# A change to a kernel

A Trainium2 kernel in raw Bass. Each change is traced through the code before it is run; then its result is given, and at the end why.

## The inputs

From the reference program:

~~~python
D_MODEL = 2048
BATCH = 1
SEQ = 512
DEPTH = 1
D_MIX = D_MODEL
POOL_WIDTH = D_MIX // 2
SSM_WIDTH = D_MIX - POOL_WIDTH
POOL_WINDOWS = (2, 4, 8, 16)
N_POOL_GROUPS = len(POOL_WINDOWS)
POOL_GROUP = POOL_WIDTH // N_POOL_GROUPS
SSM_GROUP = 16
N_SSM_GROUPS = SSM_WIDTH // SSM_GROUP
SSM_STATE = 64
PLE_DIM = 256
EPS = 1e-6
DT_MIN = 1e-3
DT_MAX = 1e-1
A_RE_MAX = -1e-4
HEAD_DIM = 128
N_HEADS_TOTAL = D_MODEL // HEAD_DIM
N_HEADS_A = N_HEADS_TOTAL // 2
N_HEADS_B = N_HEADS_TOTAL - N_HEADS_A
DIFF_QK_DIM = HEAD_DIM // 2
WIDTH_A = N_HEADS_A * HEAD_DIM
WIDTH_B = N_HEADS_B * HEAD_DIM
MIX_WIDTH = WIDTH_A + WIDTH_B
IN_PROJ_WIDTH = 3 * WIDTH_A + 3 * WIDTH_B
DILATED_PATTERNS = ((128, 1), (512, 4), (2048, 16))
D_FF = -(-8 * D_MODEL // (3 * 256)) * 256
ROPE_THETA = 10000.0
RMS_EPS = 1e-6
Q_BLOCK = 128
_drawn_inputs = setup_inputs
def setup_inputs(seed=0):
    out = dict(first_inputs(seed))
    for name, value in second_inputs(seed + 1).items():
        if name != "x":
            out[name + "_2"] = value
    return out
def setup_inputs(seed=0):
    import zlib
    import numpy as np
    out = dict(_drawn_inputs(seed))
    spreads = {}
    factors = {'norm_gain': 5.49,
     'pool_scale': 8.0,
     'a_re': 64.0,
     'a_im': 41.984,
     'log_dt': 42.064,
     'b_re': 59.024,
     'b_im': 59.128,
     'c_re': 59.432,
     'c_im': 58.4,
     'final_gain': 2.741,
     'g_pre_attn_2': 3.83,
     'g_out_a_2': 22.126,
     'lambda_k1_2': 4.821,
     'lambda_q2_2': 64.0,
     'lambda_k2_2': 64.0,
     'g_subln_b_2': 24.564,
     'g_post_attn_2': 10.019,
     'g_pre_ffn_2': 2.985,
     'g_post_ffn_2': 11.849,
     'w_ple_gate': 2.99}
    for name, (base, spread) in spreads.items():
        noise = np.random.default_rng([zlib.crc32(name.encode()), seed]).standard_normal(out[name].shape)
        drawn = base * np.exp(spread * noise) if base else spread * noise
        out[name] = __import__('jax').numpy.asarray(drawn.astype(out[name].dtype))
    for name, factor in factors.items():
        out[name] = (out[name] * factor).astype(out[name].dtype)
    return out
~~~

## The kernel

This version passes the check below. Parts that the changes do not touch are left out, as marked.

~~~python
import concourse.bass as bass
from concourse import mybir
from contextlib import ExitStack
import numpy as np
FP32 = mybir.dt.float32
FP32R = mybir.dt.float32r
I32 = mybir.dt.int32
ALU = mybir.AluOpType
ACT = mybir.ActivationFunctionType
AX = mybir.AxisListType
P = 128
S = 512
D = 2048
DT = D // P
TILES = 16
EPS = 1e-6
N_HEADS = 16
SSM_GROUPS, SSM_C, SSM_N = 64, 16, 64
MIX_TILES = 8
FF_TILES = 44
FF_CHUNK = 4
FF_CHUNKS = FF_TILES // FF_CHUNK
U_IN, U_GLU = 0, 32
U_OUT = U_GLU + 8
U_PLE = U_OUT + DT
U_PG = U_PLE + 2
U_QKV = U_PG + DT
U_OUT2 = U_QKV + 3 * N_HEADS
U_FFN = U_OUT2 + DT
FFN_UNITS = 2 * FF_CHUNK + 4
UNITS = U_FFN + FF_CHUNKS * FFN_UNITS
O_IN, O_GLU = 0, 32
O_OUT = O_GLU + 16
O_PLE = O_OUT + DT
O_PG = O_PLE + DT
O_QKV = O_PG + DT
O_OUT2 = O_QKV + 3 * N_HEADS
O_FFN = O_OUT2 + DT
FFN_OUTS = 2 * FF_CHUNK + DT
READ0 = 4
N_IN = 32
SPILL0 = MIX_TILES
SPILLS = N_IN - SPILL0
X_IN, X_GLU = 0, DT
X_OUT = X_GLU + MIX_TILES
X_PLE = X_OUT + DT
X_PG = X_PLE + 2
X_QKV = X_PG + DT
X_OUT2 = X_QKV + DT
X_FFN = X_OUT2 + DT
X_HID = X_FFN + DT
ADA_W = 1024
ADA_SLOTS = 4
ADA_PARTS = [(0, 56, 0), (0, 56, 1), (56, 80, 0), (56, 80, 1), (80, 96, 0), (80, 96, 1)]
# ... lines 55 to 61 stand in the diff
V_G1, V_GF, V_GPRE, V_GPOST, V_GPF, V_GPOF = (i * DT for i in range(6))
V_PS = 6 * DT
V_DS = V_PS + MIX_TILES
V_GOA = V_DS + MIX_TILES
V_GSB = V_GOA + 1
V_BADA = V_GSB + 1
V_W = V_BADA + 6 * DT
C_ID, C_ONE = 0, P
C_INVA, C_INVB, C_SGA, C_SGB, C_PAR, C_HALF, C_EPS, C_HPI = 256, 257, 258, 259, 260, 262, 263, 264
C_RC = 265
C_IOTA = C_RC + 64
C_MAGIC = C_IOTA + 64
C_TURN = C_MAGIC + 2
C_W = C_TURN + 1
CQ = 8
NCH = S // CQ
BG = 8
POW = CQ + 1
MAGIC = 12582912.0
TWO_PI = 6.283185307179586
PI_IN = 3.1415925
PI2_HI = 6.28125
PI2_MID = 2029.0 / 2 ** 20
PI2_LO = TWO_PI - PI2_HI - PI2_MID
LAMBDA_INIT = 0.2
BLK = [0, P, 3 * P, 6 * P]
NEG = -1.0e30
X_LOADS = [(0, 2), (2, 4), (4, 8), (8, 12), (12, 16)]
STORES = [(0, 4), (4, 8), (8, 12), (12, 14), (14, 16)]
TURN_BANK = [2, 3, 5, 6]
def scan_batch(n):
    if n == 29:
        return 7
    return (n - 9) // 3 if 9 <= n <= 27 and n % 3 == 0 else None
def build(nc, w_units, w_ada, c_row, x_t, p_t, vec_d, con_d, mask_d, ssm_par, ssm_bc, w_pool_d,
          lam_d, pos_d, out_d, x2_d, x3_d, u_d, spill_d, rope_d):
    base = (nc.sbuf_base + 31) // 32 * 32
    def at(name, off, shape, dt=FP32):
        return nc.alloc_sbuf_tensor_at(name, shape, dt, offset=base + off)
    K = 1024
    RAW = at("RAW", 0, [P, 2, TILES * P])
    WH = at("WH", 16 * K, [P, 2, TILES * P], FP32R)
    WL = at("WL", 32 * K, [P, 2, TILES * P], FP32R)
    X0 = 66 * K
    XH = at("XH", X0, [P, DT, S], FP32R)
    XL = at("XL", X0 + 32 * K, [P, DT, S], FP32R)
    B0 = X0 + 64 * K
    XV = at("XV", B0, [P, DT, S])
    SQ1 = at("SQ1", B0 + 32 * K, [P, DT, S])
    PROJ = at("PROJ", B0, [P, 2 * DT, S])
    RES = at("RES", B0, [P, DT, S])
    BB = at("BB", B0 + 32 * K, [P, DT, S])
    T0 = B0 + 64 * K
    CON = at("CON", T0, [P, C_W])
    VEC = at("VEC", T0 + 1728, [P, V_W])
    MOD = at("MOD", T0 + 2656, [P, 6 * DT])
    SIG = at("SIG", T0 + 3040, [P, 2, S])
    TMP = at("TMP", T0 + 7136, [P, S])
    SM1 = at("SM1", T0 + 9184, [P, 128])
    RSTD = at("RSTD", T0 + 9696, [P, S])
    MODH = at("MODH", T0 + 13792, [P, 6 * DT])
    assert base + T0 + 14176 <= nc.sbuf_usable_end
    CB = at("CB", 48 * K, [P, ADA_W])
    ACCB, PROD = at("ACCB", 48 * K, [P, S]), at("PROD", 50 * K, [P, S])
    ACCC = at("ACCC", 64 * K, [P, S])
    ADA = [at(f"ADA{i}", off, [P, ADA_W]) for i, off in enumerate((52 * K, 56 * K, 60 * K, T0 + 9696))]
    GF2, RC, GCOL, GATE = SM1[:, 24:40], SM1[:, 48:56], SM1[:, 64:80], SM1[:, 80:96]
    SPARE, EPS2 = SM1[:, 100:101], SM1[:, 101:102]
    AE = SM1[:, 104:108]
    G2 = GF2
    IDENT = CON[:, C_ID:C_ID + P]
    ONES = CON[:, C_ONE:C_ONE + P]
    WPOOL = at("WPOOL", X0 + 16 * K, [P, 4, 2, 256])
    PL = at("PL", X0 + 24 * K, [P, 4, S])
    PA = at("PA", X0 + 48 * K, [P, 2, 16 + S])
    PB = at("PB", X0 + 48 * K + 4224, [P, 2, 16 + S])
    PC = at("PC", X0 + 48 * K + 8448, [P, 2, 16])
# ... lines 139 to 196 left out
    with ExitStack() as ctx:
# ... lines 198 to 243 left out
        def _(sp):
# ... lines 245 to 264 left out
            def loads(first, end):
                with sp.Fori(first, end) as i:
# ... lines 267 to 302 left out
        def _(gp):
# ... lines 304 to 313 left out
            def ada_loads(first, count):
                for slot in range(ADA_SLOTS):
                    gp.dma_start(ADA[slot][:, :], w_ada[first + slot]).then_inc(ada_loaded[slot], 16)
                with gp.Fori(0, count // ADA_SLOTS - 1) as i:
                    for slot in range(ADA_SLOTS):
                        gp.wait_ge(ada_used, first + ADA_SLOTS * i + slot + 1)
                        gp.dma_start(ADA[slot][:, :], w_ada[bass.ds(first + ADA_SLOTS * (i + 1) + slot, 1)]
# ... lines 321 to 350 left out
            ada_loads(0, ADA_FIRST[2])
            gp.wait_ge(nm_ready, N_HEADS)
            ada_loads(ADA_FIRST[2], ADA_FIRST[4] - ADA_FIRST[2])
# ... lines 354 to 356 left out
            gp.wait_ge(ada_used, ADA_FIRST[4])
            ada_loads(ADA_FIRST[4], len(ADA_CHUNKS) - ADA_FIRST[4])
# ... lines 359 to 362 left out
        def token_scales(act, n, first=False):
            act.wait_ge(ms_ready, n)
            ins = act.activation(RC[:, 0:4], PS[:, 6, 0:4], ACT.Sqrt, bias=CON[:, C_EPS:C_EPS + 1], scale=1.0 / D)
            if first:
# ... lines 367 to 373 left out
        def act_attention(act, prep_hi, ada_row):
# ... lines 375 to 416 left out
            def step(i, c, prev, turned):
                h = 2 * i + c
                half, o = U_QKV // 2 + 3 * i, O_QKV + 3 * h
                for k in range(3):
                    u = 3 * c + k
                    if prev or k:
                        prep_hi(half + (u + 1) // 2, (u + 1) % 2)
# ... lines 424 to 448 left out
            prep_hi((U_LAST + 1) // 2, 1)
# ... lines 450 to 452 left out
            prep_hi((U_LAST + 2) // 2, 0)
            act.wait_ge(out_done, O_LAST + 2)
            prep_hi((U_LAST + 3) // 2, 1)
# ... lines 456 to 458 left out
            prep_hi((U_LAST + 4) // 2, 0)
# ... lines 460 to 463 left out
            prep_hi((U_LAST + 5) // 2, 1)
# ... lines 465 to 467 left out
            prep_hi(U_OUT2 // 2, 0)
            v_copy(14, True, bank=0)
            exps(15, "B")
            ada_row(2)
# ... lines 472 to 484 left out
            prep_hi(U_OUT2 // 2, 1)
# ... lines 486 to 490 left out
        def _(act):
            def prep_hi(half, slot):
                act.wait_ge(raw_loaded[slot], 16 * (half + 1))
                act.activation(WH[:, slot, :], RAW[:, slot, :], ACT.Copy).then_inc(hi_ready, 1)
            def input_hi(n):
                if n >= 2:
                    act.wait_ge(out_done, n - 1)
                prep_hi(n // 2, n % 2)
# ... lines 499 to 627 left out
            def ada_row(k):
                act.wait_ge(ada_used, ADA_FIRST[k])
                act.dma_start(CB[:, :], c_row[ADA_PARTS[k][2]]).then_inc(cb_loaded, 16)
            def ada_silu(k):
                act.wait_ge(cb_loaded, 16 * (k + 1))
                act.activation(CB[:, :], CB[:, :], ACT.Silu).then_inc(cb_ready, 1)
# ... lines 634 to 641 left out
            for j in range(8):
# ... lines 643 to 645 left out
                prep_hi((U_GLU + j + 1) // 2, (j + 1) % 2)
                if j == 0:
                    act.wait_ge(pgate_loaded, 16)
                    act.activation(PGATE[:, :, :], PGATE[:, :, :], ACT.Silu).then_inc(gates_ready, 1)
                if j == 1:
                    act.wait_ge(sgate_loaded, 16)
                    act.activation(PROJ[:, 0:8, :], PROJ[:, 0:8, :], ACT.Silu).then_inc(gates_ready, 1)
# ... lines 653 to 657 left out
                if j == 6:
# ... lines 659 to 661 left out
                    ada_row(0)
# ... lines 663 to 670 left out
            ada_silu(0)
# ... lines 672 to 677 left out
            for n in range(DT):
                prep_hi((U_OUT + n + 1) // 2, (n + 1) % 2)
# ... lines 680 to 682 left out
                    act.wait_ge(lam_v, 1)
                    act.activation(SM1[:, 18:20], SM1[:, 16:18], ACT.Exp).then_inc(lam_a, 1)
                    act.wait_ge(rope_v, 3)
                    act.dma_start(rope_d, RT[:, 2:6, :]).then_inc(rope_saved, 16)
                if n == DT - 1:
                    act.wait_ge(ple_loaded, 16)
                    act.wait_ge(ends_freed, 1)
                    for t in range(2):
                        act.activation(XH[:, t, :], SIG[:, t, :], ACT.Copy).then_inc(xh_ready, 1)
                act.wait_ge(out_done, O_OUT + n + 1)
            ada_row(1)
            def gate_hi(tiles):
                for t in tiles:
                    act.wait_ge(out_read, READ0 + O_OUT + t + 1)
                    act.activation(XH[:, t, :], RES[:, t, :], ACT.Copy).then_inc(xh_ready, 1)
            for s in range(2):
                prep_hi(U_PLE // 2 + (s + 1) // 2, (s + 1) % 2)
                gate_hi(range(2 + 7 * s, 9 + 7 * s))
                if s == 1:
                    ada_silu(1)
                act.wait_ge(out_done, O_PLE + 8 * (s + 1))
            gate_hi(range(2))
            def gate_square(t):
                act.wait_ge(sig_used, 10 + t + 1)
                act.activation(BB[:, t, :], RES[:, t, :], ACT.Square).then_inc(sq_ready, 1)
            for n in range(DT):
                prep_hi((U_PG + n + 1) // 2, (n + 1) % 2)
                if n >= 1:
                    gate_square(n - 1)
                act.wait_ge(out_done, O_PG + n + 1)
                act.wait_ge(sig_used, 8 + n + 1)
                act.activation(SIG[:, n % 2, :], PS[:, n % 2, :], ACT.Sigmoid).then_inc(sig_ready, 1)
            act.activation(SPARE, ONES[:, 0:1], ACT.Sqrt)
            gate_square(DT - 1)
            prep_hi(U_QKV // 2, 1)
            token_scales(act, 2, first=True)
            act.dma_start(x2_d, RES[:, :, :]).then_inc(saved, 16)
            act.wait_ge(ada_used, ADA_FIRST[2])
            act.dma_start(MASK[:, :, :], mask_d).then_inc(rope_loaded, 16)
            act.wait_ge(rope_saved, 16)
            act.dma_start(ROPE[:, :, :], rope_d).then_inc(rope_loaded, 16)
            modulated_hi(act, BB, 0, 0)
            act_attention(act, prep_hi, ada_row)
            ada_silu(2)
            act.wait_ge(x_ready, X_FFN)
            for n in range(DT):
                if n < 4:
                    act.dma_start(BB[:, 4 * n:4 * n + 4, :], x2_d[:, 4 * n:4 * n + 4, :]).then_inc(x2_loaded[n], 16)
                if n >= 1:
                    prep_hi((U_OUT2 + n + 1) // 2, (n + 1) % 2)
                if n == 7:
                    ada_row(3)
                    ada_silu(3)
                if n == DT - 1:
                    act.activation(SPARE, ONES[:, 0:1], ACT.Sqrt)
                act.wait_ge(out_done, O_OUT2 + n + 1)
                if n == DT - 1:
                    act.wait_ge(acc_done, DT - 1 + n - 1)
                    act.activation(SIG[:, n % 2, :], PS[:, n % 2, :], ACT.Square).then_inc(last_square, 1)
                    act.activation(RES[:, n, :], PS[:, n % 2, :], ACT.Copy, scale=GATE[:, n:n + 1])\
                       .then_inc(out_read, 1)
                    continue
                act.activation(RES[:, n, :], PS[:, n % 2, :], ACT.Copy, scale=GATE[:, n:n + 1])
                if n >= 2:
                    act.wait_ge(acc_done, DT - 1 + n - 1)
                act.activation(SIG[:, n % 2, :], PS[:, n % 2, :], ACT.Square).then_inc(out_read, 1)
            act.wait_ge(ms_ready, 3)
            act.activation(RC[:, 0:4], PS[:, 6, 0:4], ACT.Sqrt, bias=CON[:, C_EPS:C_EPS + 1], scale=1.0 / D)\
               .then_inc(sd_ready, 1)
            prep_hi(U_FFN // 2, 1)
            act.wait_ge(mean_ready, 1)
            act.activation(RC[:, 4:8], RC[:, 4:8], ACT.Sqrt).then_inc(sd_ready, 1)
            for t in range(DT):
                act.wait_ge(x_freed, DT + t + 1)
                act.activation(XH[:, t, :], RES[:, t, :], ACT.Identity,
                               bias=MOD[:, 3 * DT + t:3 * DT + t + 1]).then_inc(xh_ready, 1)
# ... lines 759 to 776 stand in the diff
                            act.activation(SIG[:, s, :], PS[:, k % 4, :], ACT.Silu).then_inc(sig_ready, 1)
                    elif not last:
                        act.wait_ge(out_done, o + 2 * FF_CHUNK + 4 * (k - 2 * FF_CHUNK + 1))
                    else:
                        q = k - 2 * FF_CHUNK
                        if q == 0:
                            act.dma_start(X3[:, :, :], x3_d).then_inc(xre_loaded, 16)
                            act.wait_ge(sig_used, 24 + FF_CHUNK * FF_CHUNKS + 2)
                            act.activation(SPARE, ONES[:, 0:1], ACT.Sqrt)
                        for t in range(4 * q, 4 * q + 4):
                            act.wait_ge(out_read, READ0 + o + 2 * FF_CHUNK + t + 1)
                            if t >= 2:
                                act.wait_ge(acc_done, 2 * (DT - 1) + t - 1)
                            act.activation(SIG[:, t % 2, :], RES[:, t, :], ACT.Square).then_inc(sq_ready, 1)
                            act.activation(RES[:, t, :], RES[:, t, :], ACT.Copy, scale=GATE[:, t:t + 1])\
                               .then_inc(scaled, 1)
            ffn(0, first=True)
            with act.Fori(1, FF_CHUNKS - 1) as c:
                ffn(c)
            ffn(FF_CHUNKS - 1, last=True)
            token_scales(act, 5)
            for n, (t0, t1) in enumerate(STORES):
                act.wait_ge(src_ready, n + 1)
                act.dma_start(out_d[:, t0:t1, :], RES[:, t0:t1, :]).then_inc(stored, 16)
            act.wait_ge(stored, 16 * len(STORES))
        @block.tensor
        def _(pe):
            def products(slot, tiles, rh, rl, bank, x0, last_use=False):
                n = len(tiles)
                for k, (w, x) in enumerate(tiles):
                    pe.wait_ge(x_ready, x0 + k + 1)
                    wh = WH[:, slot, w * P:(w + 1) * P]
                    wl = WL[:, slot, w * P:(w + 1) * P]
                    pe.matmul(PS[:, bank, :], wh, rh[:, x, :], start=k == 0, stop=False)
                    pe.matmul(PS[:, bank, :], wh, rl[:, x, :], start=False, stop=False)
                    ins = pe.matmul(PS[:, bank, :], wl, rh[:, x, :], start=False, stop=k == n - 1)
                    if last_use and k == 1:
                        ins.then_inc(ends_freed, 1)
                ins.then_inc(out_done, 1)
            FULL = [(k, k) for k in range(TILES)]
            def unit(n, slot, o, lists, bank0, banks, x0, rh=XH, rl=XL, last_use=False):
                pe.wait_ge(lo_ready, n + 1)
                for j, tiles in enumerate(lists):
                    pe.wait_ge(out_read, READ0 + o + j - banks + 1)
                    products(slot, tiles, rh, rl, bank0 + j, x0, last_use)
            def ones_sum():
                pe.wait_ge(con_loaded, 16)
                pe.wait_ge(ss_ready, 1)
                for t in range(4):
                    ins = pe.matmul(PS[:, 6, :], ONES, SQ1[:, t, :], start=t == 0, stop=t == 3)
                ins.then_inc(ms_ready, 1)
            def first_pair():
                for u, c in ((0, 0), (1, 0), (0, 1), (1, 1), (0, 2), (0, 3), (1, 2), (1, 3)):
                    if c == 0:
                        pe.wait_ge(half_lo, u + 1)
                    if c == 2:
                        pe.wait_ge(lo_ready, u + 1)
                    for x in range(4 * c, 4 * c + 4):
                        if u == 0:
                            pe.wait_ge(x_ready, x + 1)
                        wh = WH[:, u, x * P:(x + 1) * P]
                        wl = WL[:, u, x * P:(x + 1) * P]
                        pe.matmul(PS[:, u, :], wh, XH[:, x, :], start=x == 0, stop=False, skip_group_check=True)
                        pe.matmul(PS[:, u, :], wh, XL[:, x, :], start=False, stop=False, skip_group_check=True)
                        ins = pe.matmul(PS[:, u, :], wl, XH[:, x, :], start=False, stop=x == TILES - 1,
                                        skip_group_check=True)
                    if c == 3:
                        ins.then_inc(out_done, 1)
            def paired(u, x, n, x0):
                if x == 0:
                    pe.wait_ge(lo_ready, n + u + 1)
                if u == 0:
                    pe.wait_ge(x_ready, x0 + x + 1)
                wh = WH[:, u, x * P:(x + 1) * P]
                wl = WL[:, u, x * P:(x + 1) * P]
                pe.matmul(PS[:, u, :], wh, XH[:, x, :], start=x == 0, stop=False, skip_group_check=True)
                pe.matmul(PS[:, u, :], wh, XL[:, x, :], start=False, stop=False, skip_group_check=True)
# ... lines 854 to 870 left out
            def token_rows(n, diag, bank):
                pe.wait_ge(diag_ready, n)
                pe.matmul(PS[:, bank, :], ONES, diag, start=True, stop=True).then_inc(row_ready, 1)
# ... lines 874 to 915 left out
            def readout(t):
# ... lines 917 to 921 left out
                for q in range(4):
                    for first in (True, False):
                        for par in range(2):
                            g = 4 * par + q
                            w, x = (U[:, s, g, :], TZ[:, g, :]) if first else (
                                SV[:, g, 0:NCH], H[:, s, g, SSM_C:SSM_C + P])
                            ins = pe.matmul(PS[64 * par:64 * par + 64, 7, q * P:(q + 1) * P], w, x,
                                            start=first, stop=not first, skip_group_check=True)
# ... lines 930 to 997 left out
            token_sums(BB[:, 0, :], 0, ONES[:, 0:1], True, False)
            token_sums(ACC2, 4, ONES[:, 0:1], False, False)
            pe.wait_ge(sq_ready, 4 + DT)
            token_sums(BB[:, DT - 1, :], 0, ONES[:, 0:1], False, True)
            token_sums(BB[:, DT - 1, :], 4, GF2[:, DT - 1:DT], False, True).then_inc(ms_ready, 1)
            token_rows(1, TMP[:, :], 7)
# ... lines 1004 to 1038 left out
                                        start=k == 0, stop=k == b, skip_group_check=True)
                ins.then_inc(pv_done, 1)
            def outputs_turned(h):
                pe.wait_ge(ot_scaled, h + 1)
                for b in range(4):
                    ins = pe.transpose(PS[:, 4, b * P:(b + 1) * P], OT[:, b, :], IDENT)
                ins.then_inc(mt_done, 1)
            def head(i, c, kind, prev, turned):
                h = 2 * i + c
                if not prev:
                    pair(U_QKV, O_QKV, X_QKV)
                    token_rows(2, SIG[:, 0, :], 6)
                    unit(U_QKV + 2, 0, O_QKV + 2, [FULL], 2, 4, X_QKV)
                for k in range(3 if prev else 0):
                    s = (3 * c + k) % 2
                    unit(U_QKV + 3 * h + k, s, O_QKV + 3 * h + k, [FULL], s, 2, X_QKV)
                    if prev and k == 1:
                        weights_turned(h - 1)
                        if turned:
                            outputs_turned(h - 2)
                if prev:
                    weighted(h - 1, turned)
                values_turned(h)
                scores(h, kind, prev)
            head(0, 0, "A", False, False)
            head(0, 1, "A", True, False)
            with pe.Fori(1, 4) as i:
                head(i, 0, "A", True, True)
                head(i, 1, "A", True, True)
            head(4, 0, "B", True, True)
            head(4, 1, "B", True, True)
            with pe.Fori(5, 7) as i:
                head(i, 0, "B", True, True)
                head(i, 1, "B", True, True)
            unit(U_LAST, 0, O_LAST, [FULL], 0, 2, X_QKV)
            unit(U_LAST + 1, 1, O_LAST + 1, [FULL], 1, 2, X_QKV)
            weights_turned(13)
            outputs_turned(12)
            unit(U_LAST + 2, 0, O_LAST + 2, [FULL], 0, 2, X_QKV)
            weighted(13, True)
            scores(14, "B", True, values=0)
            unit(U_LAST + 3, 1, O_LAST + 3, [FULL], 1, 2, X_QKV)
            pe.wait_ge(out_read, READ0 + O_LAST + 3)
            for k in range(DT):
                if k == 4:
                    weights_turned(14)
                    outputs_turned(13)
                paired(0, k, U_LAST + 4, X_QKV)
            pe.wait_ge(mix_ready, 14)
            scores(15, "B", True, outs=-1, values=-1)
            pe.wait_ge(out_read, READ0 + O_LAST + 4)
            for k in range(DT):
                if k == 2:
                    values_turned(14, bank=0)
                if k == 7:
                    pe.wait_ge(vs_ready, 15)
                    pe.wait_ge(nm_ready, N_HEADS)
                    weighted(14, True)
                if k == 13:
                    weights_turned(15)
                paired(1, k, U_LAST + 4, X_QKV)
            outputs_turned(14)
            values_turned(15)
            pe.wait_ge(out_read, READ0 + O_OUT2 - 1)
            for k in range(DT):
                if k == 2:
                    pe.wait_ge(vs_ready, N_HEADS)
                    weighted(15, True)
                if k == 10:
                    outputs_turned(15)
                paired(0, k, U_OUT2, X_OUT2)
            unit(U_OUT2 + 1, 1, O_OUT2 + 1, [FULL], 1, 2, X_OUT2)
            with pe.Fori(1, DT // 2) as i:
                for s in range(2):
                    unit(U_OUT2 + 2 * i + s, s, O_OUT2 + 2 * i + s, [FULL], s, 2, X_OUT2)
            pe.wait_ge(acc_done, 2 * (DT - 1))
            token_sums(TMP, 0, ONES[:, 0:1], True, False)
# ... lines 1116 to 1124 stand in the diff
            down = [[(4 * m + k, k) for k in range(FF_CHUNK)] for m in range(4)]
            def ffn(c, first):
                u, o = U_FFN + FFN_UNITS * c, O_FFN + FFN_OUTS * c
                if first:
                    pair(u, o, X_FFN)
                for k in range(2 if first else 0, 2 * FF_CHUNK):
                    unit(u + k, k % 2, o + k, [FULL], k % 4, 4, X_FFN)
                for k in range(4):
                    unit(u + 2 * FF_CHUNK + k, k % 2, o + 2 * FF_CHUNK + 4 * k, down, 0, 4,
                         X_HID + FF_CHUNK * c, FH, FL)
            ffn(0, True)
            with pe.Fori(1, FF_CHUNKS) as c:
                ffn(c, False)
            pe.wait_ge(acc_done, 3 * (DT - 1))
            token_sums(TMP, 0, ONES[:, 0:1], True, False)
            pe.wait_ge(sq_ready, 4 + 2 * DT)
            token_sums(SIG[:, 1, :], 0, ONES[:, 0:1], False, True).then_inc(ms_ready, 1)
            token_rows(5, TMP[:, :], 7)
        @block.vector
        def _(v):
            def prep_lo(n, slot):
                v.wait_ge(hi_ready, n + 1)
                v.tensor_tensor(WL[:, slot, :], RAW[:, slot, :], f32(WH[:, slot, :]), ALU.subtract)\
                 .then_inc(lo_ready, 1)
            def token_diag(dst, c):
                v.tensor_tensor(dst.rearrange("p (b n) -> p b n", b=4), IDENT.unsqueeze(1).broadcast_to([P, 4, P]),
                                RC[:, c:c + 4].unsqueeze(2).broadcast_to([P, 4, P]), ALU.mult).then_inc(diag_ready, 1)
            def token_scales(n, cols=4):
                v.wait_ge(sd_ready, n)
                v.reciprocal(RC[:, 0:cols], RC[:, 0:cols])
                v.drain()
                token_diag(TMP[:, :], cols - 4)
            def square_added(t, sem, count):
                v.drain()
                v.wait_ge(sem, count)
                if t == 0:
                    ins = v.tensor_copy(TMP[:, :], SIG[:, 0, :])
                else:
                    ins = v.tensor_tensor(TMP[:, :], TMP[:, :], SIG[:, t % 2, :], ALU.add)
                ins.then_inc(acc_done, 1)
            def ada_chunk(i):
                slot = i % ADA_SLOTS
                part, t, half = ADA_CHUNKS[i]
                if i == ADA_FIRST[part]:
                    v.wait_ge(cb_ready, part + 1)
                v.wait_ge(ada_loaded[slot], 16 * (i // ADA_SLOTS + 1))
                v.tensor_tensor_reduce(ADA[slot][:, :], ADA[slot][:, :], CB[:, :], 1.0, 0.0, ALU.mult, ALU.add,
                                       (MODH if half else MOD)[:, t:t + 1]).then_inc(ada_used, 1)
            def ada_result(t0, t1):
                v.drain()
                v.tensor_tensor(MOD[:, t0:t1], MOD[:, t0:t1], MODH[:, t0:t1], ALU.add)
                v.drain()
                v.tensor_tensor(MOD[:, t0:t1], MOD[:, t0:t1], VEC[:, V_BADA + t0:V_BADA + t1], ALU.add)
            def with_ada(unit0, out0, share, chunk, evac, beside):
                for n, k in enumerate(share):
                    prep_lo(unit0 + n + 1, (n + 1) % 2)
                    for i in range(chunk, chunk + k):
                        ada_chunk(i)
                    chunk += k
                    beside(n)
                    v.drain()
                    v.wait_ge(out_done, out0 + n + 1)
                    evac(n, n % 2)
            v.drain().then_inc(out_read, READ0)
            v.drain().then_inc(sig_used, 2)
            def by_step(ap):
                return ap.rearrange("p (i k) -> p k i", i=CQ)
            def by_token(ap):
                return ap.rearrange("p (k i) -> p k i", i=CQ)
            def evac_in(n):
                bank = 2 + n if n in (2, 3) else n % 2
                v.wait_ge(out_done, n + 1)
                if n < SPILL0:
                    v.tensor_tensor(by_step(PROJ[:, n, :]), by_token(PS[:, bank, :]), by_token(RSTD[:, :]), ALU.mult)\
                     .then_inc(out_read, 1)
                    return
                if n >= SPILL0 + 2:
# ... lines 1202 to 1316 left out
            def scan(t):
# ... lines 1318 to 1320 left out
                v.tensor_tensor(TMP[:, :], SL[:, :], COS[:, :], ALU.mult)
                v.tensor_tensor(SSW[:, :], SSW[:, :], SIN[:, :], ALU.mult)
                v.drain()
                v.tensor_tensor(TMP[:, :], TMP[:, :], SSW[:, :], ALU.add).then_inc(s_used, 1)
                v.drain()
                v.tensor_tensor_scan(RR[:, :], MAG[:, :, :].rearrange("p g k -> p (g k)"), TMP[:, :], 0.0,
                                     ALU.mult, ALU.add).then_inc(r_ready, 1)
            def carried(t):
# ... lines 1329 to 1332 left out
                v.tensor_tensor(TMP[:, :], RR[:, :], COS[:, :], ALU.mult)
                v.tensor_tensor(RSW[:, :], RSW[:, :], SIN[:, :], ALU.mult)
                v.drain()
                chunks = (x[:, :].rearrange("p (g k) -> p g k", g=BG) for x in (TMP, RSW))
# ... lines 1337 to 1369 left out
            prep_lo(2, 0)
# ... lines 1371 to 1373 left out
            prep_lo(3, 1)
# ... lines 1375 to 1381 left out
            for n in range(2, N_IN):
# ... lines 1383 to 1390 left out
                if n >= 3:
                    prep_lo(n + 1, (n + 1) % 2)
# ... lines 1393 to 1456 left out
            def scan_gated(j):
# ... lines 1458 to 1460 left out
                v.tensor_tensor(TMP[:, :], PS[:, 2 * s, :], SIG[:, s, :], ALU.mult).then_inc(out_read, 2)
                v.drain()
                v.tensor_tensor(by_token(PROJ[:, j, :]), by_step(TMP[:, :]), by_token(PROJ[:, j, :]), ALU.mult)\
# ... lines 1464 to 1469 left out
            for j in range(8):
                prep_lo(U_GLU + j + 1, (j + 1) % 2)
# ... lines 1472 to 1538 left out
            for s in range(2):
                prep_lo(U_PLE + s + 1, (s + 1) % 2)
# ... lines 1541 to 1547 left out
            def evac_gate(o, s):
                v.wait_ge(sig_ready, 8 + o + 1)
                v.tensor_tensor(TMP[:, :], SIG[:, s, :], row(BB, o), ALU.mult).then_inc(out_read, 1)
                v.drain()
                v.tensor_tensor(row(RES, o), row(RES, o), TMP[:, :], ALU.add).then_inc(sig_used, 1)
# ... lines 1553 to 1560 left out
            def modulation(gain, sc):
                ts(GCOL, MOD[:, sc:sc + DT], 1.0, None, ALU.add)
                tt(GCOL, GCOL, VEC[:, gain:gain + DT], ALU.mult)
            def beside_gate(n):
                if n >= 1:
                    gate_square_added(n - 1)
                if n == DT - 1:
                    ada_result(0, 56)
                    modulation(V_GPRE, DT)
                    tt(GCOL, GCOL, VEC[:, V_GF:V_GF + DT], ALU.mult)
                    tt(GATE, MOD[:, 2 * DT:3 * DT], VEC[:, V_GPOST:V_GPOST + DT], ALU.mult)
            with_ada(U_PG, O_PG, ADA_PG, ADA_FIRST[1], evac_gate, beside_gate)
            def modulated(n, src, tile, shift, x0, second):
                v.wait_ge(row_ready, n)
                for t in range(DT + 2):
# ... lines 1576 to 1578 left out
                    if t == 3 and second is not None:
                        prep_lo(second, 1)
# ... lines 1581 to 1594 left out
            def rope(psum, dst, kind):
                cos, sin = (ROPE[:, 0, :], ROPE[:, 1, :]) if kind == "A" else (ROPE[:, 2, :], ROPE[:, 3, :])
                r = 64 if kind == "A" else 32
                v.tensor_tensor(TMP[:, :], psum, cos, ALU.mult)
# ... lines 1599 to 1603 left out
                return v.tensor_tensor(dst[:, :], TMP[:, :], RT2[:, :], ALU.add)
# ... lines 1605 to 1661 left out
            def head(i, c, kind, prev, turned=True):
# ... lines 1663 to 1667 left out
                for k in range(3):
                    slot = (3 * c + k) % 2
                    if prev:
                        prep_lo(U_QKV + 3 * h + k + 1, (slot + 1) % 2)
                    v.drain()
                    v.wait_ge(out_done, O_QKV + 3 * h + k + 1)
                    if k == 0:
                        if not prev:
                            prep_lo(U_QKV + 2, 0)
# ... lines 1677 to 1682 left out
                    elif k == 1:
                        rope(PS[:, slot, :], KR, kind).then_inc(rope_ready, 1)
                        if not prev:
                            prep_lo(U_QKV + 3, 1)
# ... lines 1687 to 1699 left out
            head(4, 1, "B", "B")
            with v.Fori(5, 7) as i:
                head(i, 0, "B", "B")
                head(i, 1, "B", "B")
            def values(h, bank, unit):
                v.wait_ge(vtr_done, h)
                v.drain()
                v.wait_ge(out_done, unit)
                v.tensor_copy(VT[:, :], PS[:, bank, :]).then_inc(vt_ready, 1)
                v.drain().then_inc(out_read, 1)
            outputs_normed(12, 0)
            maxima(13, "B")
            prep_lo(U_LAST + 1, 1)
            v.drain()
            v.wait_ge(out_done, O_LAST + 1)
            rope(PS[:, 0, :], QR, "B")
            weights(13, "B", 1)
            outputs_scaled(12)
            prep_lo(U_LAST + 2, 0)
            v.drain()
            v.wait_ge(out_done, O_LAST + 2)
            rope(PS[:, 1, :], KR, "B").then_inc(rope_ready, 1)
            prep_lo(U_LAST + 3, 1)
            outputs(13)
            prep_lo(U_LAST + 4, 0)
            outputs_normed(13, 1)
            maxima(14, "B")
            v.wait_ge(out_done, O_LAST + 3)
            rope(PS[:, 0, :], QR, "B")
            weights(14, "B", 0)
            outputs_scaled(13)
            v.drain()
            v.wait_ge(out_done, O_LAST + 4)
            rope(PS[:, 1, :], KR, "B").then_inc(rope_ready, 1)
            prep_lo(U_LAST + 5, 1)
            values(14, 0, O_LAST + 5)
            maxima(15, "B")
            prep_lo(U_OUT2, 0)
            outputs(14)
            weights(15, "B", 1)
            outputs_normed(14, 0)
            outputs_scaled(14)
            values(15, 1, O_LAST + 6)
            for t in range(5):
                mix_lo(t)
            outputs(15)
            for t in range(5, 8):
                mix_lo(t)
            outputs_normed(15, 1)
            mix_lo(8)
            outputs_scaled(15)
            for t in range(9, 13):
                mix_lo(t)
            prep_lo(U_OUT2 + 1, 1)
            for t in range(13, 16):
                mix_lo(t)
            def normed(t):
                v.wait_ge(x2_loaded[t // 4], 16)
                v.scalar_tensor_tensor(out=BB[:, t, :], in0=BB[:, t, :], scalar=VEC[:, V_GF + t:V_GF + t + 1],
                                       in1=R1ROW[:, :], op0=ALU.mult, op1=ALU.mult)
            def sums_added(t):
                last = t == DT - 2
                acc1, accb, accc = (TMP, ACCB, ACCC) if last else (PS[:, 5, :], PS[:, 3, :], PS[:, 2, :])
                square = SIG[:, t % 2, :]
                v.drain()
                v.wait_ge(out_read, READ0 + O_OUT2 + t + 1)
                if t == 0:
                    v.tensor_tensor(accb, RES[:, 0, :], BB[:, 0, :], ALU.mult)
                    v.tensor_scalar(accc, square, G2[:, 0:1], None, ALU.mult)
                    v.tensor_copy(acc1, square).then_inc(acc_done, 1)
                    return
                v.tensor_tensor(TMP[:, :], RES[:, t, :], BB[:, t, :], ALU.mult)
                v.scalar_tensor_tensor(out=accc[:, :], in0=square, scalar=G2[:, t:t + 1], in1=PS[:, 2, :],
                                       op0=ALU.mult, op1=ALU.add)
                v.drain()
                v.tensor_tensor(accb[:, :], PS[:, 3, :], TMP[:, :], ALU.add)
# ... lines 1776 to 1785 stand in the diff
                else:
                    normed(n - 1)
# ... lines 1788 to 1795 stand in the diff
            def row_scaled(row, tiles):
                w = tiles.stop - tiles.start
                v.tensor_tensor(RES[:, tiles, :], RES[:, tiles, :],
                                row.unsqueeze(1).broadcast_to([P, w, S]), ALU.mult)
                v.drain()
            def scaled_by_row(t0, t1):
                v.tensor_tensor(RES[:, t0:t1, :], RES[:, t0:t1, :],
# ... lines 1803 to 1808 stand in the diff
            v.wait_ge(ms_ready, 4)
            r, e = RC[:, 0:4], RC[:, 4:8]
            v.scalar_tensor_tensor(out=e, in0=PS[:, 4, 0:4], scalar=1.0 / D, in1=r, op0=ALU.mult, op1=ALU.mult)
            stt(e, PS[:, 4, 4:8], 2.0 / D, e, ALU.mult, ALU.add)
            tt(e, e, r, ALU.mult)
            tt(e, e, AE, ALU.add)
            ts(e, e, EPS, None, ALU.max).then_inc(mean_ready, 1)
            scaled_by_row(2, 4)
            v.wait_ge(sd_ready, 4)
            v.reciprocal(e, e)
            v.drain()
            token_diag(TMP[:, :], 4)
            scaled_by_row(4, 6)
            v.wait_ge(row_ready, 4)
            for t in range(DT + 2):
                if t < DT:
                    v.wait_ge(x3_ready, t + 1)
                    v.scalar_tensor_tensor(out=RES[:, t, :], in0=BB[:, t, :], scalar=GCOL[:, t:t + 1],
                                           in1=PS[:, 5, :], op0=ALU.mult, op1=ALU.mult).then_inc(x_freed, 1)
                if t == 1:
                    scaled_by_row(6, 8)
                if t == 2:
                    prep_lo(U_FFN + 1, 1)
                if t == 4:
                    scaled_by_row(8, 12)
                if t == 8:
                    scaled_by_row(12, 16)
                if t >= 2:
                    v.wait_ge(xh_ready, X_FFN + t - 1)
                    v.scalar_tensor_tensor(out=XL[:, t - 2, :], in0=RES[:, t - 2, :],
                                           scalar=MOD[:, 3 * DT + t - 2:3 * DT + t - 1],
                                           in1=f32(XH[:, t - 2, :]), op0=ALU.add, op1=ALU.subtract)\
                     .then_inc(x_ready, 1)
            def ffn(c, first=False, last=False):
                u, o = U_FFN + FFN_UNITS * c, O_FFN + FFN_OUTS * c
                chunk = ADA_FIRST[4]
                for k in range(FFN_UNITS):
                    if not (first and k == 0) and not (last and k == FFN_UNITS - 1):
                        prep_lo(u + k + 1, (k + 1) % 2)
                    if last:
                        for i in range(chunk, chunk + ADA_FFN[k]):
                            ada_chunk(i)
                        chunk += ADA_FFN[k]
                        if k == 2 * FF_CHUNK:
                            ada_result(80, 96)
                            tt(GATE, MOD[:, 5 * DT:6 * DT], VEC[:, V_GPOF:V_GPOF + DT], ALU.mult)
                    if k < 2 * FF_CHUNK:
                        v.drain()
                        v.wait_ge(out_done, o + k + 1)
                        if k % 2 == 0:
                            continue
                        j = k // 2
                        if first and j == 0:
                            v.wait_ge(saved, 80)
                        v.wait_ge(sig_ready, 24 + FF_CHUNK * c + j + 1)
                        v.tensor_tensor(FV[:, :], PS[:, k % 4, :], SIG[:, j % 2, :], ALU.mult).then_inc(out_read, 2)
                        v.drain()
                        v.tensor_copy(FH[:, j, :], FV[:, :]).then_inc(sig_used, 1)
                        v.drain()
                        v.tensor_tensor(FL[:, j, :], FV[:, :], f32(FH[:, j, :]), ALU.subtract).then_inc(x_ready, 1)
                    else:
                        q = k - 2 * FF_CHUNK
                        if q == 0:
                            v.drain()
                        for t in range(4 * q, 4 * q + 4):
                            v.wait_ge(out_done, o + 2 * FF_CHUNK + t + 1)
                            if first:
                                ins = v.tensor_copy(RES[:, t, :], PS[:, t % 4, :])
                            else:
                                ins = v.tensor_tensor(RES[:, t, :], RES[:, t, :], PS[:, t % 4, :], ALU.add)
                            ins.then_inc(out_read, 1)
                            if last and t >= 1:
                                square_added(t - 1, sq_ready, 4 + DT + t)
            ffn(0, first=True)
            with v.Fori(1, FF_CHUNKS - 1) as c:
                ffn(c)
            ffn(FF_CHUNKS - 1, last=True)
# ... lines 1886 to 1987 left out
~~~

## The check

Each version is built for the chip and then run in the instruction-level simulator with its race detector on. The run must end, and the outputs must be finite and agree with the reference within bounds. A version can fail by a data race, a semaphore race, a deadlock, NaN or inf, wrong values, a read of memory that it has not written, or a refusal by the build. The simulator fills memory that was never written with NaN and refuses most reads of bytes that still belong to an earlier tile.

## Change 1, to the kernel above

~~~diff
--- before.py
+++ after.py
@@ -55,7 +55,7 @@
 ADA_CHUNKS = [(k, t, h) for k, (t0, t1, h) in enumerate(ADA_PARTS) for t in range(t0, t1)]
 ADA_FIRST = [ADA_CHUNKS.index((k, t0, h)) for k, (t0, t1, h) in enumerate(ADA_PARTS)]
 ADA_OUT = ADA_PG = [4, 3] * 8
-ADA_OUT2 = [3] * 16
+ADA_OUT2 = [5] + [3] * 14 + [1]
 ADA_FFN = [4] * 8 + [0] * 4
 LAG = 5
 U_LAST, O_LAST = U_QKV + 42, O_QKV + 42
@@ -759,18 +759,22 @@
                 if t % 4 == 3:
                     act.wait_ge(x3_ready, t + 1)
                     act.dma_start(x3_d[:, t - 3:t + 1, :], BB[:, t - 3:t + 1, :]).then_inc(saved, 16)
-            ada_row(4)
-            ada_silu(4)
+            act.activation(SPARE, ONES[:, 0:1], ACT.Silu)
             def ffn(c, first=False, last=False):
                 u, o = U_FFN // 2 + FFN_UNITS // 2 * c, O_FFN + FFN_OUTS * c
                 for k in range(FFN_UNITS):
-                    if not (first and k == 0) and not (last and k == FFN_UNITS - 1):
+                    if not (first and k <= 1) and not (last and k == FFN_UNITS - 1):
                         prep_hi(u + (k + 1) // 2, (k + 1) % 2)
+                    if first and k == 3:
+                        ada_row(4)
+                        ada_silu(4)
                     if last and k == 3:
                         ada_row(5)
                         ada_silu(5)
                     if k < 2 * FF_CHUNK:
                         act.wait_ge(out_done, o + k + 1)
+                        if first and k == 0:
+                            prep_hi(u + 1, 0)
                         if k % 2 == 0:
                             s = k // 2 % 2
                             act.wait_ge(sig_used, 24 + FF_CHUNK * c + k // 2 + 1)
@@ -1116,9 +1120,9 @@
             pe.wait_ge(last_square, 1)
             token_sums(SIG[:, 1, :], 0, ONES[:, 0:1], False, True).then_inc(ms_ready, 1)
             token_sums(ACCC, 0, ONES[:, 0:1], True, False, bank=4)
+            token_rows(3, TMP[:, :], 7)
             token_sums(ACCB, 4, ONES[:, 0:1], False, False, bank=4)
             token_sums(SIG[:, 1, :], 0, G2[:, DT - 1:DT], False, True, bank=4)
-            token_rows(3, TMP[:, :], 7)
             pe.wait_ge(prod_ready, 1)
             token_sums(PROD, 4, ONES[:, 0:1], False, True, bank=4).then_inc(ms_ready, 1)
             token_rows(4, TMP[:, :], 5)
@@ -1776,10 +1780,6 @@
                 v.drain()
                 v.tensor_tensor(acc1[:, :], PS[:, 5, :], square, ALU.add).then_inc(acc_done, 1)
             for n, k in enumerate(ADA_OUT2):
-                if n >= 1:
-                    prep_lo(U_OUT2 + n + 1, (n + 1) % 2)
-                for i in range(sum(ADA_OUT2[:n]), sum(ADA_OUT2[:n + 1])):
-                    ada_chunk(ADA_FIRST[2] + i)
                 if n == 0:
                     tt(G2, GATE, GATE, ALU.mult)
                     v.wait_ge(row_copied, 1)
@@ -1788,8 +1788,9 @@
                     if n == DT - 1:
                         normed(n)
                     sums_added(n - 1)
-            ada_result(56, 80)
-            modulation(V_GPF, 4 * DT)
+                    prep_lo(U_OUT2 + n + 1, (n + 1) % 2)
+                for i in range(sum(ADA_OUT2[:n]), sum(ADA_OUT2[:n + 1])):
+                    ada_chunk(ADA_FIRST[2] + i)
             v.drain()
             v.wait_ge(out_read, READ0 + O_FFN)
             v.tensor_tensor(PROD[:, :], RES[:, DT - 1, :], BB[:, DT - 1, :], ALU.mult).then_inc(prod_ready, 1)
@@ -1803,6 +1804,8 @@
                                 PS[:, 7, :].unsqueeze(1).broadcast_to([P, t1 - t0, S]), ALU.mult)\
                  .then_inc(u_ready, t1 - t0)
             token_scales(3)
+            ada_result(56, 80)
+            modulation(V_GPF, 4 * DT)
             v.wait_ge(row_ready, 3)
             scaled_by_row(0, 1)
             scaled_by_row(1, 2)
~~~

### Trace

1. The diff, hunk by hunk.
 - `ADA_OUT2` becomes `[5] + [3] * 14 + [1]`. It sets how many ada chunks each output tile carries and touches `CB`, `ADA[slot]`, `MOD`/`MODH`, `ada_used`.
 - ACT: `ada_row(4)`/`ada_silu(4)` move from before the FFN to `first and k == 3`. A dummy Silu into `SPARE` takes their place. The `prep_hi(u + 1, 0)` of k=1 moves behind k=0's `out_done` wait.
 - PE: `token_rows(3, TMP, 7)` moves ahead of the `ACCB` and `G2` sums in bank 4.
 - Vector loop: `prep_lo` and the chunks move behind `sums_added(n - 1)`.
 - Vector: `ada_result(56, 80)` and `modulation(V_GPF, 4 * DT)` move behind `token_scales(3)`.

2. Chunk count. 5 + 42 + 1 = 48. Parts 2 and 3 are (56,80,0) and (56,80,1), 24 each, so 48. The `ada_used` total reaches `ADA_FIRST[4]` as before, and the gpsimd wait on it is met.

3. Does the part change at chunk 24 deadlock? Chunks done after trip n number 5 + 3n: 5, 8, ..., 23 after n=6. Trip 7 runs relative chunks 23, 24, 25. Chunk 24 waits `cb_ready` 4, given by `ada_silu(3)`. ACT at n=7 runs `prep_hi` for U_OUT2+8, then `ada_row(3)`, which waits for `ada_used` at `ADA_FIRST[3]`, that is chunk 23 finished. Vector's trip 7 needs `out_read` of tile 6 (ACT n=6) and `hi_ready` of U_OUT2+8 (already issued), then finishes chunk 23. ACT then refills `CB` and vector goes on. No cycle, and `CB` is overwritten only after its last part-2 reader has completed.

4. Does the loop order starve PE or ACT? `prep_lo(U_OUT2 + 1, 1)` stands before the loop. Trip n gives low part n+1 after `sums_added(n - 1)`, which waits for the evacuation of tile n-1. Tile n-1 needs low part n-1, given at trip n-2 or earlier. ACT at tile n waits `acc_done` 15 + n - 1, which is `sums_added(n - 2)` in trip n-1. For n=15 that is 29, given by t=13 in trip 14. Trip 15 gives 30, which PE awaits by `pe.wait_ge(acc_done, 2 * (DT - 1))`. `prep_lo(U_OUT2 + 16, 0)` uses ACT's `prep_hi` at n=15. Closed.

5. What memory do the chunks read, now that they follow the sums? `ada_chunk` multiplies by `CB[:, :]`, placed `at("CB", 48 * K, [P, ADA_W])`: 1024 fp32, bytes 48K to 52K. The same region has `ACCB` at 48K (512 fp32, 48K to 50K) and `PROD` at 50K. Who writes `ACCB`, and when? In `sums_added`, `last = t == DT - 2` selects `accb = ACCB` for t=14, which is called in trip n=15. Trips 1 to 14 write PSUM banks 5, 3, 2 and `TMP`, so their chunks see an intact `CB`.

6. Trip 15 in order:
 - `normed(14)`, `normed(15)`.
 - `sums_added(14)`: `v.tensor_tensor(accb[:, :], PS[:, 3, :], TMP[:, :], ALU.add)` writes 48K to 50K.
 - A drain, then the `TMP` sum with `acc_done`.
 - `prep_lo(U_FFN, 0)`.
 - `ada_chunk` for relative index 5 + 42 = 47, since `ADA_OUT2[15]` is 1.

 Chunk 47 is part 3, t = 79, half 1. Its `CB` is 512 values of the sum of RES*BB followed by 512 correct silu(c) values. The removed lines ran the chunks before `sums_added(14)`, so the last read of `CB` came before the overwrite. Does anything reload `CB` between? `ada_row(3)` was issued at n=7, and the next load is `ada_row(4)` in the FFN. Nothing does.

7. Is it a race? The writer and the reader are both on vector, and `v.drain()` stands after the `accb` write. PE only reads `ACCB`. The chunk does not write `CB`. So the order is definite, and the value is finite and wrong.

8. Where it goes. `MODH[:, 79]` is added to `MOD[:, 79]` in `ada_result(56, 80)`. `modulation(V_GPF, 4 * DT)` reads `MOD[:, 64:80]`, so `GCOL` column 15 is wrong. Then `RES[:, 15, :]` for the FFN input is `BB[:, 15, :]` times that column: 128 of 2048 features for all tokens get a wrong scale. Half of that chunk's dot product is taken with unrelated numbers, so the fault reaches every output row through the FFN. The size of `w_ada` is not printed, but the replaced factors are sums over 15 tiles of products, not silu values, so a tiny effect is unlikely.

9. PE hunk. Could the early `token_rows(3)` deadlock? It waits `diag_ready` 3, from vector's `token_scales(3)`, which waits `sd_ready` 3 from ACT after `ms_ready` 3. PE increments `ms_ready` with the SIG sum before that point. Vector's preceding waits are `out_read` READ0 + O_FFN, given by ACT at n=15. Vector does not need `ms_ready` 4 before the diagonal. The interposed matmul is in bank 7 while the open group is in bank 4. By the Trainium skill's PSUM page a first matmul clears bits only in its own bank and quadrants, so bank 4's bits survive. The second diagonal in `TMP` comes after vector's `row_ready` 3. Closed.

10. `ada_result` move. `MOD` 48 to 63 is read by ACT as a bias only after `x_freed`, which vector increments later. `GCOL` is first read in that same later loop. `ada_result` begins with a drain, after chunk 47. `ts`/`tt` are defined in lines left out.

11. ACT hunk. k=0 waits `out_done` o+1 and then preps slot 0 (unit 2), the same guard that the old k=1 prep had. k=1 issues none, and k=2 preps unit 3 in slot 1 after o+2. The `hi_ready` order is unchanged. `ada_row(4)` at k=3 comes after `x_freed`, so after `ms_ready` 4, when PE has read `ACCB` and `PROD`. `cb_ready` 5 is given long before vector's `last` call reads it. `ada_row(5)` needs 16 chunks, given by 4 per k for k = 0..3. The dummy Silu writes `SM1` column 100, apart from the columns in use. Closed.

12. Weighing. The waits and banks close. The certain fault on every schedule is chunk 47 reading `CB` after `ACCB` has replaced its first 2048 bytes. The forecast is that the run ends without a race and with finite values, and that the comparison with the reference fails through FFN scale tile 15. The remaining doubt is whether the error stays within the bounds.

Verdict before the run: it gives wrong values (chance of passing: 5 in 100).

### Result

The version read memory that it had not written, or went out of bounds.

~~~text
RuntimeError: Attempt to read data for sbuf tensor CB_67 (id: 24) accessed memory that's potentially conflicting with
  - ACCB_68 (line 100, 
~~~

## Trying a fix

Steps 5 and 6 found it. The refused read of `CB_67` is chunk 47's; `ACCB_68` owns the bytes since tile 14's sum. Line 100 is the helper's allocation; the message is cut there. The count list must finish all 48 chunks by trip 14.

~~~diff
--- before.py
+++ after.py
@@ -56,5 +56,5 @@
 ADA_FIRST = [ADA_CHUNKS.index((k, t0, h)) for k, (t0, t1, h) in enumerate(ADA_PARTS)]
 ADA_OUT = ADA_PG = [4, 3] * 8
-ADA_OUT2 = [5] + [3] * 14 + [1]
+ADA_OUT2 = [6] + [3] * 14 + [0]
 ADA_FFN = [4] * 8 + [0] * 4
 LAG = 5
~~~

6 + 42 + 0 is still 48, so chunk 47 runs in trip 14, before `ACCB` is written in trip 15. Chunk 23 now ends trip 6 and chunk 24 opens trip 7, where ACT's `ada_row(3)` and `ada_silu(3)` at tile 7 need nothing later from vector. `PROD` is also written after every `CB` read. The remaining doubt is a second fault in the moved FFN or `MOD` lines. Chance of passing: 89 in 100.

The patched version passed the check.

The run bears out that no read of `CB` now comes between the `ACCB` write and the reload by `ada_row(4)`; the patched version was not run on a chip. It cures the fault and adds no wait. It gives up the chunk beside the last tile, and trip 0 carries six. By the code, moving the chunk loop ahead of `sums_added` would also mend it (not run). "`PROD` is also written after every `CB` read" holds for parts 0 to 3 alone: parts 4 and 5 read `CB` in the FFN, after it has been loaded again.

## Why change 1 failed

The deciding rule is the check's own: most reads of bytes that belong to another tile are refused, and the chunk's read of `CB` is one of them. Before the change each trip ran its chunks ahead of `sums_added(n - 1)`, so the last trip's chunks had read `CB` when `ACCB` was written. A chip has no such refusal. By the code's addresses it would multiply 512 sums of products as if they were silu values and spoil `MOD` column 79 (not run).

The trace in hindsight. Steps 5 and 6 reached the right pair of tensors. Step 7 asked only "Is it a race?" and concluded "the value is finite and wrong". It assumed that a stale read runs on to the comparison, but the check refuses most reads of bytes belonging to another tile, and the two `at(...)` lines give `CB` and `ACCB` separate names over the same bytes. The run therefore stops before any value is compared. Step 12 repeats the error in "the run ends without a race and with finite values". Step 8's path through `MODH[:, 79]` to `GCOL` column 15 describes the arithmetic without the refusal (not run). The counts in steps 2, 3 and 4 recount correctly. The patched version passed with the other hunks in place, and no second fault showed.

To carry over. When a loop's reads are moved behind its writes, check every trip, the last included, for a write to an overlaid buffer through another name. If one lands before a read through the old name, and those bytes are not written again through the old name in between, forecast, for most reads, the simulator's refusal of that read ahead of wrong values.
